# A change to a kernel

A Trainium2 kernel in raw Bass. Each change is traced through the code before it is run; then its result is given, and at the end why.

## The inputs

From the reference program:

~~~python
D_MODEL = 1024
BATCH = 1
SEQ = 256
DEPTH = 1
HEAD_DIM = 64
GRID_W = 64
NA_HEADS = 8
NA_KH_MAX = 8
NA_KW = 16
NA_QCB = NA_KW
NA_SPAN = 2 * NA_KW
SW_HEADS = 8
SW_KV_HEADS = 2
SW_WINDOW = 128
SW_BLOCK = 128
T5_BUCKETS = 32
T5_MAX_DIST = 128
FFN_HIDDEN = -(-8 * D_MODEL // (3 * 256)) * 256
A_W = NA_HEADS * HEAD_DIM
B_QW = SW_HEADS * HEAD_DIM
B_KVW = SW_KV_HEADS * HEAD_DIM
IN_WIDTHS = [A_W, A_W, A_W, B_QW, B_KVW, B_KVW, D_MODEL, D_MODEL]
IN_WIDTH = sum(IN_WIDTHS)
IN_SPLITS = list(np.cumsum(IN_WIDTHS)[:-1])
RMS_EPS = 1e-6
NEG_INF = -1e30
CHUNK = 64
MIX_WIDTH = D_MODEL
RET_WIDTH = MIX_WIDTH // 2
RWKV_WIDTH = MIX_WIDTH - RET_WIDTH
RET_HEADS = 4
RET_HEAD_DIM = RET_WIDTH // RET_HEADS
RWKV_HEAD_DIM = 64
RWKV_HEADS = RWKV_WIDTH // RWKV_HEAD_DIM
DECAY_LORA = 64
AAA_LORA = 64
GATE_LORA = 128
RWKV_COLS = 3 * RWKV_WIDTH + DECAY_LORA + AAA_LORA + GATE_LORA
IN_COLS = 4 * RET_WIDTH + RWKV_COLS
N_GROUPS = 4
EXPERTS_PER_GROUP = 8
TOP_K = 2
def setup_inputs(seed=0):
    out = dict(first_inputs(seed))
    for name, value in second_inputs(seed + 1).items():
        if name != "x":
            out[name + "_2"] = value
    return out
def setup_inputs(seed=0):
    import zlib
    import numpy as np
    out = dict(_drawn_inputs(seed))
    spreads = {}
    factors = {'q_norm_a': 3.502,
     'k_norm_a': 3.23,
     'q_norm_b': 4.144,
     'k_norm_b': 4.974,
     'sink_b': 6.514,
     't5_table': 3.097,
     'ret_gn_gain_2': 3.738,
     'rwkv_k_k_2': 3.939,
     'rwkv_gn_gain_2': 7.001,
     'norm2_gain_2': 2.877,
     'b_route_group_2': 8.0,
     'b_route_expert_2': 3.577,
     'final_norm_gain_2': 2.852}
    for name, (base, spread) in spreads.items():
        noise = np.random.default_rng([zlib.crc32(name.encode()), seed]).standard_normal(out[name].shape)
        drawn = base * np.exp(spread * noise) if base else spread * noise
        out[name] = __import__('jax').numpy.asarray(drawn.astype(out[name].dtype))
    for name, factor in factors.items():
        out[name] = (out[name] * factor).astype(out[name].dtype)
    return out
~~~

## The kernel

This version passes the check below. Parts that the changes do not touch are left out, as marked.

~~~python
from contextlib import ExitStack
import numpy as np
import concourse.bass as bass
from concourse import mybir
F32 = mybir.dt.float32
F32R = mybir.dt.float32r
I32 = mybir.dt.int32
ALU = mybir.AluOpType
ACT = mybir.ActivationFunctionType
AX = mybir.AxisListType.X
P = 128
T = 256
NT = T // P
# ... lines 14 to 16 left out
GRID_W = 64
# ... lines 18 to 21 left out
NQKV = 3 * A_W + 512 + 256
FFN = 2816
FFK = FFN // P
# ... lines 25 to 27 left out
RET_H, RET_D = 4, 128
RW_H = 8
CH = 64
NCH = T // CH
# ... lines 32 to 40 left out
SLOT = 4096
# ... lines 42 to 46 left out
    at, out = base, {}
# ... lines 48 to 56 left out
LM = layout(("M", 14 * 1024), ("fT", FTC * 257), ("RT", 2048), ("gap", 498), ("N", 4096), base=B0)
LE = layout(("G", 256), ("Gw", 256), ("GT", 256), ("sg", 512), ("h", 512), ("hT", 512), base=NQ * QUAD)
ARENA = max(L1["end"], LM["end"], LE["end"])
CHUNK = 2048
# ... lines 61 to 64 left out
W_NAT = (L1["nat"][0], L1["nat"][0] + NQKV)
W_PROB, W_PROBT, W_SPARE = (place(L1[n][0]) for n in ("prob", "probT", "spare"))
W_RING = (place(SLOT), place(SLOT + CHUNK), place(LM["M"][0] + CHUNK))
W_FFN = place(LF["end"])
# ... lines 69 to 75 stand in the diff
ROWS = layout(("sink", 8), ("brt", 36), ("ret_gn", 512), ("rw_gn", 512))
def constants():
    c = np.zeros((P, CST["end"]), np.float32)
    def put(name, a):
        lo, hi = CST[name]
        c[:, lo:hi] = np.asarray(a, np.float32).reshape(P, hi - lo)
# ... lines 82 to 92 left out
    put("mAd", (i < p) & (p // 16 == i // 16))
    put("m16T", (p < i) & (p // 32 == i // 32) & (p // 16 != i // 16))
    put("m32T", (p < i) & (p // 64 == i // 64) & (p // 32 != i // 32))
# ... lines 96 to 101 stand in the diff
    half = RET_D // 2
# ... lines 103 to 105 left out
    put("cos", tile(np.cos(ang)))
    put("sin", tile(np.sin(ang)))
# ... lines 108 to 111 left out
    first = dec[:, :P, :].transpose(1, 0, 2).reshape(P, -1)
# ... lines 113 to 125 left out
def plan_fills():
    f = []
    def add(who, *key):
        f.append((key, who))
# ... lines 130 to 161 left out
    for br in range(2):
# ... lines 163 to 185 left out
    for c in RW_ORDER:
        add("dve", "rw", c)
        if c == 6:
            add("act", "rb", 2)
        if c == 3:
            for k in ("z", "za"):
# ... lines 192 to 211 stand in the diff
    add("dve", "bonus")
# ... lines 213 to 234 left out
        for t, par in Y_AFTER.get(c, ()):
# ... lines 236 to 253 left out
RW_ORDER = (6, 2, 3, 0, 1, 4, 5)
# ... lines 255 to 258 left out
def build(nc, A, out):
# ... lines 260 to 266 left out
    last = {index[key] % 8 for key in (("rank", 0), ("rank", 1), ("count",))}
    MB = [b for b in range(8) if b not in last]
    MB += sorted(last)
    with ExitStack() as ctx:
        def sb(name, shape, dt=F32):
            return ctx.enter_context(nc.sbuf_tensor(name, shape, dt))
        def sem(name):
            return ctx.enter_context(nc.semaphore(name))
# ... lines 275 to 288 left out
        cols = sb("cols", [P, COLS["end"]])
        rows = sb("rows", [P, ROWS["end"]])
        lora = sb("lora", [P, 512])
# ... lines 292 to 298 stand in the diff
        psum = ctx.enter_context(nc.psum_tensor("psum", [P, 8, 512], F32))
        def area(lay, name, *shape, of=None):
            lo, hi = lay[name]
# ... lines 302 to 312 left out
        def con(name):
            lo, hi = CST[name]
            return cst[:, lo:hi]
        def colp(name, k=None):
            lo, hi = COLS[name]
            return cols[:, lo:hi] if k is None else cols[:, lo + k:lo + k + 1]
        def row(name):
            lo, hi = ROWS[name]
# ... lines 321 to 329 left out
        negmax, esink, sums = (st[:, 64 + 32 * n:96 + 32 * n] for n in range(3))
# ... lines 331 to 351 left out
        f_r, f_k, f_v = (fT[:, 4 * n:4 * n + 4, 1:257] for n in range(3))
# ... lines 353 to 358 stand in the diff
        rsc = (mslot(3), piece(M0 + 5 * 1024, 4, P))
# ... lines 360 to 367 left out
        AtP, frP = (f[:].rearrange("p (a k) t -> p a k t", a=2) for f in (featL, featT))
        ynat, ytmp = natl["A"], natl["B"]
        S = piece(LM["RT"][0], NCH, 4, 64)
        PC = sb("PC", [P, 4, NCH])
# ... lines 372 to 399 left out
        first_in = sem("first_in")
# ... lines 401 to 407 stand in the diff
        hT_lo = sem("hT_lo")
        filled = sem("psum_filled")
# ... lines 410 to 426 left out
        lerp_ready = sem("lerp_ready")
# ... lines 428 to 433 stand in the diff
        rw_ready = sem("rw_ready")
# ... lines 435 to 443 left out
        quad_in = [[sem(f"quad_in{n}_{k}") for k in range(4)] for n in range(NQ)]
# ... lines 445 to 449 left out
        padded = [sem(f"padded_{n}") for n in ("A", "r")]
# ... lines 451 to 469 left out
        RPB = rpb.shape[1]
        rpb_copies = nc.dram_tensor("rpb_copies", (8, GRID_W, RPB), F32, kind="Internal").ap()
# ... lines 472 to 490 left out
        for u in range(-(-FFK // 4)):
            kn = min(4, FFK - 4 * u)
# ... lines 493 to 507 left out
        for br in range(2):
# ... lines 509 to 521 left out
        def wview(name, part=0, of=None):
            n = uname[name]
# ... lines 524 to 575 stand in the diff
            if step == CHUNK // 2:
                return high[:].rearrange("p (k n) -> p k n", k=k), view, rounded
# ... lines 578 to 584 stand in the diff
        def lo_cols(g, k, lo, n):
            return chunks[g][1](ring_r)[:, k, lo:lo + n]
        def wait_chunk_read(eng, g):
            if chunk_last[g]:
                wait_filled(eng, *chunk_last[g])
            else:
# ... lines 591 to 601 stand in the diff
            eng.wait_ge(emptied[who_of[key]], turn[key] + 1)
        def bank(*key):
            return psum[:, index[key] % 8, :]
        class Steps:
            def __init__(self, eng, s):
                self.eng, self.sem, self.n, self.drains = eng, s, 0, 0
            def link(self, ins):
                ins.then_inc(self.sem, 1)
                self.n += 1
                self.eng.wait_ge(self.sem, self.n)
            def empty(self, who, ins, *key):
                assert who_of[key] == who and turn[key] == self.drains, (key, turn[key], self.drains)
                self.drains += 1
                ins.then_inc(emptied[who], 1)
                self.eng.wait_ge(emptied[who], self.drains)
# ... lines 617 to 625 left out
        def bc(ap, n):
            return ap.unsqueeze(len(ap.shape)).to_broadcast([*ap.shape, n])
        @block.sync
        def _(sp):
            for t in range(NT):
                nc.sync.dma_start(x[:, t, :], A["x"][t * P:(t + 1) * P, :]).then_inc(x_in[t], 16)
            for n, parts in enumerate(units):
# ... lines 633 to 638 left out
                if n == 0:
                    off, k, w, src = parts[0]
                    for h in range(2):
                        cols_ = slice(w // 2 * h, w // 2 * (h + 1))
                        nc.sync.dma_start(piece(off, k, w)[:, :, cols_], src[:, :, cols_]).then_inc((first_in, slot_in[0])[h], 16)
                    continue
                for off, k, w, src in parts:
                    nc.sync.dma_start(piece((n % NSLOT) * SLOT + off, k, w), src).then_inc(slot_in[n % NSLOT], 16)
# ... lines 647 to 657 left out
            def moe_stream(r, first):
                if first:
# ... lines 660 to 664 left out
                    wait_filled(sp, "wo2", 0, 1)
                    load_quad(0, 2, pieces=range(3))
                    wait_filled(sp, "wo2", 1, 0)
                    load_quad(0, 2, pieces=(3,))
                    wait_filled(sp, "wo2", 1, 1)
# ... lines 670 to 693 left out
        def _(pool):
# ... lines 695 to 701 left out
            for h in range(8):
                for half in range(2):
                    src = bass.AP(tensor=rpb_copies.tensor, offset=h * GRID_W * RPB + (5 - half) * 31 + 15,
                                  ap=[[RPB - 1, GRID_W], [31, 6], [1, GRID_W]])
                    nc.gpsimd.dma_start(biasA[64 * half:64 * half + 64, h], src).then_inc(biasA_in, 16)
            wait_emptied(pool, "t5")
            nc.gpsimd.dma_start(t5_copies, tb_sb.unsqueeze(1).to_broadcast([8, P, REL])).then_inc(t5_stored, 16)
# ... lines 709 to 717 stand in the diff
                pool.wait_ge(beside, 2 * n + 1)
# ... lines 719 to 729 left out
            wait_filled(pool, "wo2", 1, 1)
# ... lines 731 to 738 left out
            def link(ins):
                ins.then_inc(share_step, 1)
                steps[0] += 1
                pool.wait_ge(share_step, steps[0])
# ... lines 743 to 749 left out
        def _(pe):
            at = [0]
            def begin(*key):
                n = index[key]
                assert n == at[0], (key, n, at[0])
                at[0] += 1
                if n >= 8:
                    wait_emptied(pe, *fills[n - 8][0])
                return psum[:, n % 8, :]
            def end(ins):
                ins.then_inc(filled, 1)
            mm, tr = nc.tensor.matmul, nc.tensor.transpose
# ... lines 762 to 797 left out
            def project(key, name, c, first=False):
                b = begin(*key).rearrange("p (t n) -> p t n", t=NT)
                g = chunk_of[name, c]
                wait_split(pe, g)
                for t in range(NT):
                    ins = project_tile(b, g, t, first=first)
                end(ins)
# ... lines 805 to 818 left out
            def turn_qk(*names):
                for name in names:
                    s = ("qa", "ka", "qb", "kb").index(name)
                    for t in range(NT):
                        if name == "kb":
                            src = [kdup[:, t, kv, :] for kv in range(2)]
# ... lines 825 to 840 left out
            def scores(i):
                br, t, g = i // 4, i // 2 % 2, i % 2
                banks = [begin("S", i, par).rearrange("p (a k) -> p a k", a=2) for par in range(2)]
# ... lines 844 to 915 left out
            banks = {(t, n): begin("down", t, n) for n in range(2) for t in range(NT)}
# ... lines 917 to 932 left out
            def lora_up(name, lo, sem_, src):
# ... lines 934 to 940 left out
            for c in RW_ORDER:
# ... lines 942 to 944 left out
                if c == 3:
# ... lines 946 to 958 stand in the diff
                               lambda: pe.wait_ge(rot_ready, t + 1))
            for j in range(3):
                b = begin("rs", j)
                for name in ("q", "k"):
                    wait_emptied(pe, "rT", name, 1)
                if j < 2:
                    for a in range(2):
                        ins = mm(b[:, T * a:T * a + T], rkT[:, 2 * j + a, 0:P], rqT[:, 2 * j + a, :], start=True, stop=True)
                else:
# ... lines 968 to 974 stand in the diff
                for a in range(4):
                    for kt in range(t + 1):
                        lhs = rsc[0][:, a, t * P:(t + 1) * P] if kt == 0 else rsc[1][:, a, :]
# ... lines 978 to 984 stand in the diff
                    transposes(("natl", w, t), [src[w][:, k, t * P:(t + 1) * P] for k in range(4)],
                               lambda: pe.wait_ge(rw_ready, 1))
            b = begin("bonus")
# ... lines 988 to 992 left out
            def mat(name):
                lhs, rhs = sides[name]
                for t in range(NT):
                    for par in range(2):
                        b = begin("mat", name, t, par).rearrange("p (i q) -> p i q", i=4)
                        side_r = name in ("Arb", "Ark")
                        pe.wait_ge(padded[side_r], 2)
# ... lines 1000 to 1066 left out
            def outputs(t, par):
                b = begin("Y", t, par)
                for p2 in range(2):
                    wait_emptied(pe, "U", 2 * t + 1, p2)
                    wait_emptied(pe, "mat", "Ark", t, p2)
# ... lines 1072 to 1083 left out
            for c in range(NCH):
                t, ro = c // 2, 64 * (c % 2)
                tok = slice(CH * c, CH * c + CH)
                banks = [begin("U", c, par) for par in range(2)]
# ... lines 1088 to 1127 left out
                project_tile(ahead[c], chunk_of[("wo2", 0), c], 0)
# ... lines 1129 to 1134 left out
                project_tile(ahead[c], chunk_of[("wo2", 0), c], 1, range(DK // 2))
# ... lines 1136 to 1138 left out
                    end(project_tile(ahead[j], chunk_of[("wo2", 0), j], 1, range(DK // 2, DK)))
# ... lines 1140 to 1255 left out
        def _(act):
# ... lines 1257 to 1267 left out
            def root(lo, n, d, k):
                n_roots[0] += 1
                act.wait_ge(var_ready, n_roots[0])
                s = st[:, lo:lo + n]
                fn(s, s, ACT.Sqrt, scale=1.0 / d, bias=eps_col[:, k:k + 1]).then_inc(root_ready, 1)
# ... lines 1273 to 1349 left out
            first = {n: chunk_of[n, 0] for n in (("p1", 5), ("br", 0), ("wo", 0), ("ffn", 0), ("down", 0), ("rw", 3), ("p2", 0),
                                              ("wo2", 0))}
            root(*QK_SUMS[1], HD, 0)
            for i in range(9):
# ... lines 1354 to 1359 left out
                if i < 8:
# ... lines 1361 to 1375 left out
                    wait_filled(act, "p1", u, c)
# ... lines 1377 to 1398 left out
            squares(1, lambda t: wait_emptied(act, "wo", 1, 1))
# ... lines 1400 to 1402 left out
            for u in range(FFK // 2):
                high_part(first["ffn", 0] + 2 * u + 4)
                wait_emptied(act, "gate", u)
# ... lines 1406 to 1414 left out
            squares(2, lambda t: wait_emptied(act, "down", t, 1))
            high_part(first["rw", 3] + 2)
            for n, c in enumerate(RW_ORDER):
# ... lines 1418 to 1424 left out
                if c == 3:
                    for name, dst, bias in (("z", sw, "w0"), ("za", sa, "a0")):
                        for h in range(2):
                            wait_filled(act, name, h)
                            b = bank(name, h).rearrange("p (f t) -> p f t", f=2)
                            a.link(fn(dst[:, 2 * h, :], b[:, 0, :], ACT.Sigmoid, bias=colp(bias, 2 * h)))
                            empty(fn(dst[:, 2 * h + 1, :], b[:, 1, :], ACT.Sigmoid, bias=colp(bias, 2 * h + 1)), name, h)
# ... lines 1432 to 1440 stand in the diff
                    a.link(fn(Ein, Ls, ACT.Exp, scale=-DECAY))
                    fn(Eex, Le, ACT.Exp, scale=-DECAY).then_inc(decay_ready, 1)
            def ret_move(u, c):
                wait_filled(act, "p2", u, c)
                if 2 * u + c + 3 < 8:
                    high_part(first["p2", 0] + 2 * u + c + 3)
                lo = 512 * u + 256 * c
                b = bank("p2", u, c).rearrange("p (t n) -> p t n", t=NT)
                for t in range(NT):
                    ins = fn(retn[:, t, lo:lo + 256], b[:, t, :], ACT.Silu if u == 3 else ACT.Copy, scale=st[:, 4 + t:5 + t])
                    if t == 0:
                        a.link(ins)
                empty(ins, "p2", u, c)
# ... lines 1454 to 1472 stand in the diff
            for t in range(NT):
# ... lines 1474 to 1477 left out
            dst = {"P2": P2, "P4": P4, "P8T": P8T, "T16T": TT, "T32T": TT, "TT": TT, "Z1": Z, "Z2": Z}
# ... lines 1479 to 1516 left out
            squares(3, lambda t: wait_emptied(act, "wo2", 1, 1))
            for t in range(NT):
                wait_emptied(act, "logit", t)
                fn(xn[:, t, :].rearrange("p (k q) -> p k q", k=DK), x[:, t, :].rearrange("p (q k) -> p k q", k=DK), ACT.Copy,
                   scale=st[:, 6 + t:7 + t]).then_inc(xn_ready, 1)
# ... lines 1522 to 1548 left out
        def _(dve):
# ... lines 1550 to 1552 left out
            tt, ts, stt = nc.vector.tensor_tensor, nc.vector.tensor_scalar, nc.vector.scalar_tensor_tensor
            red = nc.vector.tensor_reduce
            roots = [0]
            def root(ins, ap, meanwhile=None):
                ins.then_inc(var_ready, 1)
                roots[0] += 1
                if meanwhile:
                    meanwhile()
                dve.wait_ge(root_ready, roots[0])
                link(nc.vector.reciprocal(ap, ap))
# ... lines 1563 to 1567 left out
            def norm():
                for t in range(NT):
                    ts(xn[:, t, :], x[:, t, :], inverse(0, t), None, ALU.mult).then_inc(xn_ready, 1)
# ... lines 1571 to 1581 left out
            def resid_low(n, j):
                highs[0] += 1
                dve.wait_ge(feat_hi, highs[0])
                v_, high, low = (ffn_v, *ffn_parts) if n == 1 else (featL, featR, featLR)
# ... lines 1586 to 1591 stand in the diff
                for t, h in places:
                    wait_filled(dve, "nt", 0, t, h)
                    gain = bc(colp("norm0")[:, 4 * h:4 * h + 4], P)
# ... lines 1595 to 1601 stand in the diff
                    tt(view(featLR, t, h), view(featL, t, h), view(featR, t, h).bitcast(F32), ALU.subtract).then_inc(feat_lo, 1)
# ... lines 1603 to 1608 left out
            for k, e in enumerate((EPS, 1e-5, 64e-5)):
                nc.vector.memset(eps_col[:, k:k + 1], e).then_inc(eps_ready, 1)
            dve.wait_ge(ident_in, 32)
# ... lines 1612 to 1618 stand in the diff
                sums_of = []
                for u, lo, H in units_:
                    wait_emptied(dve, "p1", u, 0 if u == 4 else 1)
# ... lines 1622 to 1625 left out
                    sums_of.append(s)
                    ins = red(s, tmp[:, :, 0:64 * H].rearrange("p t (h d) -> p t h d", h=H), AX, ALU.add)
# ... lines 1628 to 1634 stand in the diff
                    for t in range(NT):
                        s = s_both[:, t]
                        q3 = nat[:, t, lo:lo + 64 * H].rearrange("p (h d) -> p h d", h=H)
                        if u == 4:
                            dst = kdup[:, t].rearrange("p v (c d) -> p v c d", c=2)
                            tt(dst, q3.unsqueeze(2).to_broadcast([P, 2, 2, 64]), bc(bc(s, 2), 64), ALU.mult)                                .then_inc(qk_ready, 1)
# ... lines 1641 to 1653 stand in the diff
                    wait_filled(dve, "S", i, par)
# ... lines 1655 to 1670 left out
                    ts(m, m, -1.0, None, ALU.mult).then_inc(max_ready, 1)
            def weighted(i):
# ... lines 1673 to 1683 left out
                link(nc.vector.reciprocal(s, s))
                wait_filled(dve, "PV", i)
# ... lines 1686 to 1703 stand in the diff
                        dve.wait_ge(gates_ready, br + 1)
                        g = sig[:, t, 1024 * br + 512 * n:1024 * br + 512 * n + 512]
                        empty(tt(g, g, bank("br", br, n, t), ALU.mult), "br", br, n, t)
# ... lines 1707 to 1745 stand in the diff
                    xs = x[:, t, 512 * n:512 * n + 512]
                    empty(tt(xs, xs, bank("down", t, n), ALU.add), "down", t, n)
            for j in range(4):
# ... lines 1749 to 1758 stand in the diff
            def lerp(c0, n, diff=dtmp):
                cur = fT[:, c0:c0 + n, 1:257]
                link(tt(diff[:, 0:n, :], fT[:, c0:c0 + n, 0:256], cur, ALU.subtract))
                for c in range(n):
                    link(stt(fT[:, c0 + c, 1:257], diff[:, c, :], colp("mu", c0 + c), fT[:, c0 + c, 1:257],
# ... lines 1764 to 1807 stand in the diff
                wait_emptied(dve, "p2", 1, 1)
# ... lines 1809 to 1811 left out
                cos = con("cos")[:, 64 * t:64 * t + 64].unsqueeze(1).to_broadcast([P, 8, 64])
                sin = con("sin")[:, 64 * t:64 * t + 64].unsqueeze(1).to_broadcast([P, 8, 64])
                link(tt(w4[:, 0], x1, cos, ALU.mult))
                link(tt(w4[:, 1], x2, sin, ALU.mult))
                link(tt(w4[:, 2], x1, sin, ALU.mult))
# ... lines 1817 to 1822 stand in the diff
                lo = CST["dec"][0] + 512 * j
                empty(tt(dst, bank("rs", j), cst[:, lo:lo + 512], ALU.mult), "rs", j)
            def head_norm(y, work, H, src, emptied_key, after_mean=None, at_root=None):
# ... lines 1826 to 1837 left out
                    link(ins)
# ... lines 1839 to 1854 stand in the diff
                tt(y, y, retn[:, t, 1536:2048], ALU.mult).then_inc(mixed_ready, 1)
# ... lines 1856 to 1881 left out
            dst = {"P2T": P2T, "P4T": P4T}
            extra = {"Aak": (AakT, "mlt"), "Arb": (ArbT, "mle"), "Ark": (ArkT, "mle")}
            for name, who in INVERSE:
                if who == "dve":
                    for t in range(NT):
                        for par in range(2):
# ... lines 1888 to 1893 left out
                            else:
                                dve.wait_ge(x0_ready, 2 * t + par + 1)
# ... lines 1896 to 1902 stand in the diff
                r = slice(64 * (c % 2), 64 * (c % 2) + 64)
# ... lines 1904 to 1924 left out
            for t in range(NT):
# ... lines 1926 to 1928 left out
                head_norm(y, w, RW_H, y, None, *((first_lows, lambda: low_moved("mT", 1, 0)) if t else ()))
# ... lines 1930 to 1936 stand in the diff
                empty(tt(xs, xs, bank("wo2", n // 2, n % 2).rearrange("p (t n) -> p t n", t=NT), ALU.add), "wo2", n // 2, n % 2)
# ... lines 1938 to 1944 stand in the diff
# ... lines 1945 to 1963 left out
            first_max(one2, m2, lambda: tt(by_group(oh1), one1[:, :, 1:5], bc(chosen, 8), ALU.mult).then_inc(oh1_ready, 1))
# ... lines 1965 to 1975 left out
            nc.vector.reciprocal(w1, w1).then_inc(share_ready, 1)
# ... lines 1977 to 2015 left out
            with dve.If(most > CAP):
                with dve.Fori(1, ROUNDS) as r:
                    with dve.If(most > r * CAP):
                        ts(rank, rank, -float(CAP), None, ALU.add).then_inc(shifted, 1)
# ... lines 2020 to 2030 left out
            for t in range(NT):
                dve.wait_ge(rms_ready, NT * 4 + t + 1)
                s = st[:, 8 + t:9 + t]
                nc.vector.reciprocal(s, s).then_inc(factor_ready, 1)
# ... lines 2035 to 2039 left out
def kernel(**inputs):
# ... lines 2041 to 2044 left out
    two = lambda a: np.concatenate([a[0], a[0]])[:, None]
# ... lines 2046 to 2068 left out
    A = {k: nc.dram_tensor(f"in_{k}", a.shape, F32, kind="ExternalInput").ap() for k, a in arrays.items()}
# ... lines 2070 to 2073 left out
~~~

## The check

Each version is built for the chip and then run in the instruction-level simulator with its race detector on. The run must end, and the outputs must be finite and agree with the reference within bounds. A version can fail by a data race, a semaphore race, a deadlock, NaN or inf, wrong values, a read of memory that it has not written, or a refusal by the build. The simulator fills memory that was never written with NaN and refuses most reads of bytes that still belong to an earlier tile. The race detector takes semaphore waits and drains, with what follows from them, as order. Queue order serves between TensorE's matmuls and transposes, except in the row-tile case below; on another engine it does not order a compute instruction's write after an earlier compute instruction's read, whatever the distance. It also counts as data races, when nothing orders them, two engines on one PSUM bank and 32-partition quadrant, reads included; two matmuls from different row tiles of one tiling mode into one bank and quadrant; and two Pool instructions in which different Q7 cores both read or both write the same 16 partitions, the cores being counted from each operand's start partition. A wait on an engine's compute instruction covers its earlier compute instructions. Most reads of SBUF or PSUM bytes last written under another tensor's name are refused, padding included.

## Change 1, to the kernel above

~~~diff
--- before.py
+++ after.py
@@ -69,7 +69,7 @@
 assert LM["N"] == (W_PROBT[0], W_SPARE[0] + CHUNK) and L1["prob"][0] >= LF["end"] + 3 * CHUNK
 CST = layout(("ident", 128), ("reset", T), ("winm", 64), ("wina", 64), ("slot", CAP), ("desc", 8),
              ("mAdT", 128), ("mAd", 128), ("m16T", 128), ("m32T", 128), ("mlt", 128), ("mle", 128),
-             ("same", 128), ("sel", 2), ("before", 128), ("ones", 128), ("cos", 128), ("sin", 128),
+             ("same", 128), ("pick", 128), ("sel", 2), ("before", 128), ("ones", 128), ("cos", 128), ("sin", 128),
              ("dec", 1536))
 COLS = layout(("norm0", 8), ("norm1", 8), ("norm2", 8), ("norm3", 8), ("qa", 1), ("ka", 1), ("qb", 1), ("kb", 1),
               ("mu", FTC), ("w0", 4), ("a0", 4), ("k_k", 4), ("k_a", 4), ("r_k", 4))
@@ -96,6 +96,7 @@
     put("mlt", (p < i) & (p // 64 == i // 64))
     put("mle", (p <= i) & (p // 64 == i // 64))
     put("same", p // 64 == i // 64)
+    put("pick", (p % 16 == 0) & (p // 16 % 2 == i // 64))
     put("sel", p // 64 == np.arange(2)[None, :])
     put("before", p < i)
     put("ones", np.ones((P, P)))
@@ -192,20 +193,22 @@
                 for b in range(2):
                     add("act", k, b)
         if c == 0:
+            add("act", "ss")
+        if c == 4:
             for b in range(2):
-                add("act", "ss", b)
+                add("dve", "kn", b)
     for u in range(3):
         for c in range(2):
             add("act", "p2", u, c)
+    add("act", "p2", 3, 0)
     for s in ("q", "k"):
         for t in range(NT):
             add("act", "rT", s, t)
     for j in range(3):
         add("dve", "rs", j)
-    add("act", "p2", 3, 0)
+    add("act", "p2", 3, 1)
     for t in range(NT):
         add("dve", "ro", t)
-    add("act", "p2", 3, 1)
     for w in ("A", "B", "K", "V"):
         for t in range(NT):
             add("act", "natl", w, t)
@@ -292,7 +295,7 @@
         gup = sb("gup", [P, 512])
         wr = sb("wr", [P, DK, 36])
         t5b = sb("t5b", [33, 8])
-        st = sb("st", [P, 512])
+        st = sb("st", [P, 256])
         rt = sb("rt", [P, 1024])
         cnt = sb("cnt", [P, 2], I32)
         gain3 = sb("gain3", [P, DK])
@@ -353,6 +356,7 @@
         At, Bt = (piece(LM["RT"][0] + 1024 * n, 4, T) for n in range(2))
         natl = {w: piece(LM["N"][0] + 1024 * n, NT, 512) for n, w in enumerate("ABKV")}
         dtmp, kk, kk2, sw, sa, Ls, Le = (mslot(n) for n in range(7))
+        knorm = kk2[:, 0, :]
         Einv, Ein, Eex, kp, rk, BhT, KhT = sw, Ls, Le, kk2, dtmp, sa, kk2
         retn = piece(M0 + 7 * 1024, NT, 2048)
         rqT, rkT = (piece(M0 + n * 1024, 4, T) for n in (11, 6))
@@ -401,7 +405,7 @@
         slot_in = [sem(f"slot_in{n}") for n in range(NSLOT)]
         down_read = sem("down_read")
         hi_ready = sem("hi_ready")
-        lo_ready = {w: sem(f"lo_ready_{w}") for w in ("dve", "pool")}
+        lo_ready = sem("lo_ready")
         feat_hi = sem("feat_hi")
         feat_lo = sem("feat_lo")
         hT_hi = sem("hT_hi")
@@ -428,6 +432,7 @@
         lora_act = sem("lora_act")
         kk_ready = sem("kk_ready")
         kk2_ready = sem("kk2_ready")
+        kn_ready = sem("kn_ready")
         scan_ready = sem("scan_ready")
         decay_ready = sem("decay_ready")
         rot_ready = sem("rot_ready")
@@ -524,52 +529,48 @@
             off, k, w, _ = units[n][part]
             return piece((n % NSLOT) * SLOT + off, k, w, of=of)
         chunks, chunk_of, chunk_last = [], {}, []
-        def chunk(name, c, view, hi, last, by):
+        def chunk(name, c, view, hi, last):
             chunk_of[name, c] = len(chunks)
-            chunks.append((name, view, hi, by))
+            chunks.append((name, view, hi))
             chunk_last.append(last)
         def cols256(name, c):
             return lambda of: wview(name, 0, of)[:, :, 256 * c:256 * c + 256]
         ring = (*W_SIG, W_QK, W_SPARE)
         for n in range(9):
             u, c = n // 2, n % 2
-            chunk(("p1", u), c, cols256(("p1", u), c), ring[n % 4], ("p1", u, c), "dve")
+            chunk(("p1", u), c, cols256(("p1", u), c), ring[n % 4], ("p1", u, c))
         for n in range(8):
             u, c = 5 + n // 2, n % 2
-            chunk(("p1", u), c, cols256(("p1", u), c), (W_SPARE, W_NAT)[n % 2], ("p1", u, c), "pool" if n > 1 else "dve")
+            chunk(("p1", u), c, cols256(("p1", u), c), (W_SPARE, W_NAT)[n % 2], ("p1", u, c))
         ring = (W_SPARE, W_NAT, W_QK, W_PROB)
         for br in range(2):
             for c in range(2):
                 chunk(("br", br), c, lambda of, br=br, c=c: wview(("br", br), 0, of)[:, :, 512 * c:512 * c + 512], ring[2 * br + c],
-                      ("br", br, c, 1), "pool")
+                      ("br", br, c, 1))
         ring = (W_SPARE, W_NAT, W_FFN, W_PROB)
         for n in range(4):
-            chunk(("wo", n // 2), n % 2, cols256(("wo", n // 2), n % 2), ring[n], ("wo", n // 2, n % 2), "pool")
+            chunk(("wo", n // 2), n % 2, cols256(("wo", n // 2), n % 2), ring[n], ("wo", n // 2, n % 2))
         ring = (W_FFN, W_PROBT, W_PROB, W_SPARE)
         for n in range(FFK):
             u, c = n // 2, n % 2
-            chunk(("ffn", u), c, lambda of, u=u, c=c: wview(("ffn", u), c, of), ring[n % 4], (("gate", "up")[c], u),
-                  "pool" if n < 4 else "dve")
+            chunk(("ffn", u), c, lambda of, u=u, c=c: wview(("ffn", u), c, of), ring[n % 4], (("gate", "up")[c], u))
         for n in range(FFK // 2):
             chunk(("down", n // 2), n % 2, lambda of, n=n: wview(("down", n // 2), 0, of)[:, 2 * (n % 2):2 * (n % 2) + 2, :],
                   ring[(FFK + n) % 4],
-                  ("down", 1, 1) if n == FFK // 2 - 1 else None, "dve")
+                  ("down", 1, 1) if n == FFK // 2 - 1 else None)
         ring = (W_PROBT, W_SPARE, W_FFN)
         for n, c in enumerate(RW_ORDER):
-            chunk(("rw", c // 2), c % 2, cols256(("rw", c // 2), c % 2), ring[n % 3], ("rw", c), "dve" if n < 2 else "pool")
+            chunk(("rw", c // 2), c % 2, cols256(("rw", c // 2), c % 2), ring[n % 3], ("rw", c))
         for n in range(8):
-            chunk(("p2", n // 2), n % 2, cols256(("p2", n // 2), n % 2), ring[(n + len(RW_ORDER)) % 3], ("p2", n // 2, n % 2),
-                  "pool")
+            chunk(("p2", n // 2), n % 2, cols256(("p2", n // 2), n % 2), ring[(n + len(RW_ORDER)) % 3], ("p2", n // 2, n % 2))
         for n in range(4):
-            chunk(("wo2", n // 2), n % 2, cols256(("wo2", n // 2), n % 2), W_RING[n % 3], ("wo2", n // 2, n % 2), "dve")
-        before, lo_level, taken, made = [], [], {}, {"dve": 0, "pool": 0}
-        for g, (_, _, hi, by) in enumerate(chunks):
+            chunk(("wo2", n // 2), n % 2, cols256(("wo2", n // 2), n % 2), W_RING[n % 3], ("wo2", n // 2, n % 2))
+        before, taken = [], {}
+        for g, (_, _, hi) in enumerate(chunks):
             before.append(taken.get(hi))
             taken[hi] = g
-            made[by] += 1
-            lo_level.append(made[by])
         def hi_view(g):
-            _, view, hi, _ = chunks[g]
+            _, view, hi = chunks[g]
             view, rounded, high = view(arena), view(ring_r), hi_r[hi]
             k, n = view.shape[1], view.shape[2]
             step = hi[1] - hi[0]
@@ -578,7 +579,7 @@
             high = high[:].rearrange("p (a r) -> p a r", a=2)[:, :, 0:CHUNK // 2].rearrange("p a (k n) -> p a k n", n=n)
             return [high] + [w.rearrange("p (a k) n -> p a k n", a=2) for w in (view, rounded)]
         def hi_cols(g, k, lo, n):
-            _, view, hi, _ = chunks[g]
+            _, view, hi = chunks[g]
             at_ = k * view(arena).shape[2] + lo
             at_ = hi[at_ // (CHUNK // 2)] - hi[0] + at_ % (CHUNK // 2)
             return hi_r[hi][:, at_:at_ + n]
@@ -591,11 +592,7 @@
                 name, c = next(key for key, n in chunk_of.items() if n == g)
                 eng.wait_ge(down_read, 2 * name[1] + c + 1)
         def wait_split(eng, g):
-            eng.wait_ge(lo_ready[chunks[g][3]], lo_level[g])
-        def low_part(eng, tensor_tensor, g):
-            eng.wait_ge(hi_ready, g + 1)
-            high, view, low = hi_view(g)
-            tensor_tensor(low, view, high.bitcast(F32), ALU.subtract).then_inc(lo_ready[chunks[g][3]], 1)
+            eng.wait_ge(lo_ready, g + 1)
         def wait_filled(eng, *key):
             eng.wait_ge(filled, index[key] + 1)
         def wait_emptied(eng, *key):
@@ -709,9 +706,6 @@
             pool.wait_ge(t5_stored, 16)
             src = bass.AP(tensor=t5_copies.tensor, offset=P - 1, ap=[[REL - 1, P], [P * REL, 8], [1, EXT]])
             nc.gpsimd.dma_start(biasB, src).then_inc(biasB_in, 16)
-            for g, c in enumerate(chunks):
-                if c[3] == "pool":
-                    low_part(pool, nc.gpsimd.tensor_tensor, g)
             wait_filled(pool, "p2", 3, 1)
             for n, f in enumerate((AtP, frP)):
                 nc.gpsimd.memset(f[64:128, 0], 0.0).then_inc(beside, 1)
@@ -946,13 +940,24 @@
                     lora_up("z", 0, lora_act, tanh_w[:])
                     lora_up("za", 64, lerp_ready, fT[64:128, 12, 1:257])
                 if c == 0:
+                    b = begin("ss")
+                    pe.wait_ge(kk2_ready, 1)
+                    for f in range(4):
+                        ins = mm(b[32 * f:32 * f + 32, 0:T], con("same")[:, 0:P:4], kk2[:, f, :], start=True, stop=True,
+                                 skip_group_check=True)
+                    end(ins)
+                if c == 4:
                     for h in range(2):
-                        b = begin("ss", h)
-                        pe.wait_ge(kk2_ready, 1)
-                        end(mm(b, con("same"), kk2[:, 2 * h:2 * h + 2, :].rearrange("p a b -> p (a b)"), start=True, stop=True))
+                        b = begin("kn", h).rearrange("p (f t) -> p f t", f=2)
+                        pe.wait_ge(kn_ready, 1)
+                        for f in range(2):
+                            r = slice(32 * (2 * h + f), 32 * (2 * h + f) + 32)
+                            ins = mm(b[:, f, :], con("pick")[r], knorm[r], start=True, stop=True)
+                        end(ins)
             for u in range(3):
                 for c in range(2):
                     project(("p2", u, c), ("p2", u), c)
+            project(("p2", 3, 0), ("p2", 3), 0)
             for s, name in enumerate(("q", "k")):
                 for t in range(NT):
                     transposes(("rT", name, t), [retn[:, t, 512 * s + P * k:512 * s + P * (k + 1)] for k in range(4)],
@@ -968,7 +973,7 @@
                     for a in range(4):
                         ins = mm(b[:, P * a:P * a + P], rkT[:, a, P:T], rqT[:, a, P:T], start=True, stop=True)
                 end(ins)
-            project(("p2", 3, 0), ("p2", 3), 0)
+            project(("p2", 3, 1), ("p2", 3), 1)
             for t in range(NT):
                 b = begin("ro", t)
                 wait_emptied(pe, "rs", 2 * t if t else 1)
@@ -978,7 +983,6 @@
                         ins = mm(b[:, P * a:P * a + P], lhs, retn[:, kt, 1024 + P * a:1024 + P * (a + 1)],
                                  start=kt == 0, stop=kt == t)
                 end(ins)
-            project(("p2", 3, 1), ("p2", 3), 1)
             src = {"A": At, "B": BhT, "K": KhT, "V": f_v}
             for w in "ABKV":
                 for t in range(NT):
@@ -1432,9 +1436,8 @@
                     act.wait_ge(kk_ready, 1)
                     fn(kk2, kk, ACT.Square).then_inc(kk2_ready, 1)
                 if c == 0:
-                    for h in range(2):
-                        wait_filled(act, "ss", h)
-                        empty(fn(kk2[:, 2 * h:2 * h + 2, :].rearrange("p a b -> p (a b)"), bank("ss", h), ACT.Sqrt), "ss", h)
+                    wait_filled(act, "ss")
+                    empty(fn(knorm, bank("ss")[:, 0:T], ACT.Sqrt), "ss")
                 if c == 1:
                     act.wait_ge(scan_ready, 1)
                     a.link(fn(Einv, Ls, ACT.Exp, scale=DECAY))
@@ -1454,19 +1457,19 @@
             for u in range(3):
                 for c in range(2):
                     ret_move(u, c)
+            ret_move(3, 0)
             for name, dst in (("q", rqT), ("k", rkT)):
                 for t in range(NT):
                     wait_filled(act, "rT", name, t)
                     empty(fn(dst[:, :, t * P:(t + 1) * P], bank("rT", name, t).rearrange("p (k q) -> p k q", k=4), ACT.Copy),
                           "rT", name, t)
-            ret_move(3, 0)
-            for t in range(NT):
-                root(48, RET_H, RET_D, 1)
             ret_move(3, 1)
             for w in "ABKV":
                 for t in range(NT):
                     wait_filled(act, "natl", w, t)
                     empty(fn(natl[w][:, t, :], bank("natl", w, t), ACT.Copy), "natl", w, t)
+                if w in "BV":
+                    root(48, RET_H, RET_D, 1)
             for par in range(2):
                 r = slice(64 * par, 64 * par + 64)
                 fn(frP[r, par], f_r[r], ACT.Copy).then_inc(padded[1], 1)
@@ -1586,6 +1589,10 @@
                 cols_ = slice(2 * j, 2 * j + 2)
                 tt(low[:, cols_, :], v_[:, cols_, :], high[:, cols_, :].bitcast(F32), ALU.subtract).then_inc(feat_lo, 1)
             highs = [0]
+            def low_part(g):
+                dve.wait_ge(hi_ready, g + 1)
+                high, view, low = hi_view(g)
+                tt(low, view, high.bitcast(F32), ALU.subtract).then_inc(lo_ready, 1)
             def norm_T(*weights):
                 places = [(t, h) for t in range(NT) for h in range(2)]
                 view = lambda f, t, h: f[:, 4 * h:4 * h + 4, t * P:(t + 1) * P]
@@ -1595,7 +1602,7 @@
                     empty(tt(view(featL, t, h), bank("nt", 0, t, h).rearrange("p (k q) -> p k q", k=4), gain, ALU.mult),
                           "nt", 0, t, h)
                 for g in weights:
-                    low_part(dve, tt, g)
+                    low_part(g)
                 for t, h in places:
                     highs[0] += 1
                     dve.wait_ge(feat_hi, highs[0])
@@ -1612,7 +1619,7 @@
             norm()
             norm_T(0)
             for g in range(1, 6):
-                low_part(dve, tt, g)
+                low_part(g)
             tmp = area(L1, "prob", 4, 512)[:, 0:2, :]
             for units_, (s_lo, s_n), lows in zip((((0, 0, 8), (1, 512, 8)), ((3, 1536, 8), (4, 2048, 2))), QK_SUMS, ((6, 7), ())):
                 at = s_lo
@@ -1628,7 +1635,7 @@
                     if at < s_lo + s_n:
                         link(ins)
                         for g in lows:
-                            low_part(dve, tt, g)
+                            low_part(g)
                 root(ins, st[:, s_lo:s_lo + s_n])
                 for u, lo, H in units_:
                     s_both = sums_of.pop(0)
@@ -1641,13 +1648,13 @@
                         else:
                             tt(q3, q3, bc(s, 64), ALU.mult).then_inc(qk_ready, 1)
                 if lows:
-                    low_part(dve, tt, 8)
+                    low_part(8)
                     dve.wait_ge(params_in, PARAMS_IN)
                     dve.wait_ge(biasA_in, 16 * 16)
                     flat = biasA.rearrange("p h j k -> p (h j) k")
                     link(tt(flat, flat, con("winm").unsqueeze(1).to_broadcast([P, 48, 64]), ALU.mult))
                     link(tt(flat, flat, con("wina").unsqueeze(1).to_broadcast([P, 48, 64]), ALU.add))
-            low_part(dve, tt, chunk_of[("p1", 5), 0])
+            low_part(chunk_of[("p1", 5), 0])
             def softmax_in(i):
                 br, t, g = i // 4, i // 2 % 2, i % 2
                 for par in range(2):
@@ -1686,18 +1693,20 @@
                 dst = xn[:, t, 512 * br + 256 * g:512 * br + 256 * g + 256].rearrange("p (a b d) -> p a b d", a=2, b=2)
                 empty(tt(dst, bank("PV", i)[:, 0:256].rearrange("p (a b d) -> p a b d", a=2, b=2),
                          bc(s.rearrange("p (b a) -> p a b", b=2), 64), ALU.mult), "PV", i)
+            first = {n: chunk_of[n, 0] for n in (("p1", 5), ("br", 0), ("wo", 0), ("ffn", 0), ("down", 0), ("rw", 3), ("p2", 0))}
             for i in range(9):
                 if i == 4:
                     dve.wait_ge(biasB_in, 16)
                 if i < 8:
                     softmax_in(i)
-                if i == 0:
-                    low_part(dve, tt, chunk_of[("p1", 5), 1])
+                    low_part(first["p1", 5] + i + 1)
                 if i >= 1:
                     weighted(i - 1)
+            low_part(first["br", 0] + 1)
             for br in range(2):
                 if br == 1:
                     low_moved("oT", 1, 1)
+                    low_part(first["br", 0] + 3)
                 for n in range(2):
                     for t in range(NT):
                         wait_filled(dve, "br", br, n, t)
@@ -1707,39 +1716,49 @@
                         if br:
                             ya = sig[:, t, 512 * n:512 * n + 512]
                             tt(ya, ya, g, ALU.add).then_inc(y_ready, 1)
+                    if br:
+                        low_part(first["wo", 0] + n)
+                    elif n == 0:
+                        low_part(first["br", 0] + 2)
             for h in range(2):
                 for t in range(NT):
                     low_moved("yT", t, h)
-            first = {n: chunk_of[n, 0] for n in (("ffn", 0), ("down", 0), ("rw", 3))}
+            low_part(first["wo", 0] + 2)
             for n in range(4):
                 wait_filled(dve, "wo", n // 2, n % 2)
                 xs = x[:, :, 256 * n:256 * n + 256]
                 empty(tt(xs, xs, bank("wo", n // 2, n % 2).rearrange("p (t n) -> p t n", t=NT), ALU.add), "wo", n // 2, n % 2)
+                if n == 0:
+                    low_part(first["wo", 0] + 3)
                 if n >= 2:
                     resid_low(1, n - 2)
                 if n:
                     resid_gain(1, n - 1)
+                if n >= 2:
+                    low_part(first["ffn", 0] + n - 2)
             resid_gain(1, 3)
             for j in range(2, 4):
                 resid_low(1, j)
             diagonals(1)
+            for n in range(2, 4):
+                low_part(first["ffn", 0] + n)
             rows2 = inv_rows.unsqueeze(1).to_broadcast([P, 2, T])
             wait_emptied(dve, "rb", 1)
             for u in range(FFK // 2):
                 wait_filled(dve, "gate", u)
                 empty(tt(silu_t[:, u % 2, :].rearrange("p (f t) -> p f t", f=2), bank("gate", u).rearrange("p (f t) -> p f t", f=2),
                          rows2, ALU.mult), "gate", u)
-                low_part(dve, tt, first["ffn", 0] + 2 * u + 4)
+                low_part(first["ffn", 0] + 2 * u + 4)
                 wait_filled(dve, "up", u)
                 dve.wait_ge(silu_done, u + 1)
                 h = hTl[:, 2 * u:2 * u + 2, :]
                 empty(tt(h.rearrange("p f t -> p (f t)"), silu_t[:, u % 2, :], bank("up", u), ALU.mult), "up", u)
                 tt(h, h, rows2, ALU.mult).then_inc(h_scaled, 1)
-                low_part(dve, tt, first["ffn", 0] + 2 * u + 5)
+                low_part(first["ffn", 0] + 2 * u + 5)
                 dve.wait_ge(hT_hi, u + 1)
                 tt(hT_parts[1][:, 2 * u:2 * u + 2, :], h, hT_parts[0][:, 2 * u:2 * u + 2, :].bitcast(F32), ALU.subtract).then_inc(hT_lo, 1)
             for g in range(first["down", 0] + 4, first["rw", 3] + 1):
-                low_part(dve, tt, g)
+                low_part(g)
             for n in range(2):
                 for t in range(NT):
                     wait_filled(dve, "down", t, n)
@@ -1749,10 +1768,9 @@
                 resid_gain(2, j)
             for j in range(4):
                 resid_low(2, j)
-            low_part(dve, tt, first["rw", 3] + 1)
+            low_part(first["rw", 3] + 1)
             link(nc.vector.memset(fT[:, :, 0:1], 0.0))
             diagonals(2)
-            wait_emptied(dve, "rb", 2)
             def rw_move(c):
                 wait_filled(dve, "rw", c)
                 empty(tt(fT[:, 2 * c:2 * c + 2, 1:257], bank("rw", c).rearrange("p (f t) -> p f t", f=2), rows2, ALU.mult), "rw", c)
@@ -1764,44 +1782,57 @@
                              ALU.mult, ALU.add))
             def percol(name):
                 return bc(colp(name), T)
+            low_part(first["rw", 3] + 2)
+            wait_emptied(dve, "rb", 2)
             rw_move(6)
             lerp(12, 2)
             dve.sem_inc(lerp_ready, 1)
+            low_part(first["rw", 3] + 3)
             rw_move(2)
+            low_part(first["rw", 3] + 4)
             rw_move(3)
             lerp(4, 4)
             tt(kk, f_k, percol("k_k"), ALU.mult).then_inc(kk_ready, 1)
+            low_part(first["rw", 3] + 5)
             wait_emptied(dve, "z", 1)
             for c in range(4):
                 link(nc.vector.tensor_tensor_scan(Ls[:, c, :], con("reset"), sw[:, c, :], 0.0, ALU.mult, ALU.add))
             tt(Le, Ls, sw, ALU.subtract).then_inc(scan_ready, 1)
             rw_move(0)
+            low_part(first["rw", 3] + 6)
+            wait_emptied(dve, "ss")
+            link(ts(knorm, knorm, 1e-12, None, ALU.max))
+            nc.vector.reciprocal(knorm, knorm).then_inc(kn_ready, 1)
             wait_emptied(dve, "za", 1)
             for c in range(4):
                 link(ts(dtmp[:, c, :], sa[:, c, :], 1.0, colp("k_a", c), ALU.subtract, ALU.mult))
-            wait_emptied(dve, "ss", 1)
-            link(ts(kk2, kk2, 1e-12, None, ALU.max))
-            link(nc.vector.reciprocal(kk2, kk2))
-            link(tt(kk, kk, kk2, ALU.mult))
+            rw_move(1)
+            low_part(first["p2", 0])
+            rw_move(4)
+            for h in range(2):
+                wait_filled(dve, "kn", h)
+                ks = kk[:, 2 * h:2 * h + 2, :]
+                empty(tt(ks, ks, bank("kn", h).rearrange("p (f t) -> p f t", f=2), ALU.mult), "kn", h)
             link(stt(kp, dtmp, 1.0, f_k, ALU.add, ALU.mult))
             link(tt(sa, kk, sa, ALU.mult))
-            rw_move(1)
+            low_part(first["p2", 0] + 1)
+            rw_move(5)
             lerp(0, 4)
-            link(tt(rk, f_r, kp, ALU.mult))
-            link(tt(rk, rk, percol("r_k"), ALU.mult))
+            for c in range(4):
+                link(stt(rk[:, c, :], f_r[:, c, :], colp("r_k", c), kp[:, c, :], ALU.mult, ALU.mult))
+            low_part(first["p2", 0] + 2)
             dve.wait_ge(decay_ready, 1)
             link(nc.vector.tensor_copy(PC[:], Ein.rearrange("p f (c s) -> p f c s", c=NCH)[:, :, :, CH - 1]))
             link(stt(At, kk, -1.0, Eex, ALU.mult, ALU.mult))
+            low_part(first["p2", 0] + 3)
             link(tt(Bt, sa, Einv, ALU.mult))
             link(tt(f_k, kp, Einv, ALU.mult))
             link(tt(f_r, f_r, Ein, ALU.mult))
+            low_part(first["p2", 0] + 4)
             for dst, src in ((BhT, Bt), (KhT, f_k)):
-                for c in range(4):
-                    ins = tt(dst[:, c, :].rearrange("p (c s) -> p c s", c=NCH), src[:, c, :].rearrange("p (c s) -> p c s", c=NCH),
-                             bc(PC[:, c, :], CH), ALU.mult)
-                    link(ins)
-            rw_move(4)
-            rw_move(5)
+                by_chunk = lambda ap: ap.rearrange("p f (c s) -> p f c s", c=NCH)
+                link(tt(by_chunk(dst), by_chunk(src), bc(PC[:], CH), ALU.mult))
+            low_part(first["p2", 0] + 5)
             lerp(8, 4, kk)
             dve.sem_inc(rw_ready, 1)
             for t in range(NT):
@@ -1817,6 +1848,7 @@
                 link(tt(w4[:, 3], x2, cos, ALU.mult))
                 link(tt(x1, w4[:, 0], w4[:, 1], ALU.subtract))
                 tt(x2, w4[:, 2], w4[:, 3], ALU.add).then_inc(rot_ready, 1)
+                low_part(first["p2", 0] + 6 + t)
             for j in range(3):
                 wait_filled(dve, "rs", j)
                 dst = (rsc[0][:, 2 * j:2 * j + 2, :] if j < 2 else rsc[1]).rearrange("p a b -> p (a b)")
@@ -1839,16 +1871,16 @@
                 link(tt(work, y, y, ALU.mult))
                 root(red(q, per(work), AX, ALU.add), q, at_root)
                 link(tt(per(y), per(y), bc(q, d), ALU.mult))
+            wait_filled(dve, "p2", 3, 1)
+            for par in range(2):
+                r = slice(64 * par, 64 * par + 64)
+                nc.vector.tensor_copy(AtP[r, par], At[r]).then_inc(padded[0], 1)
             dve.wait_ge(rot_ready, NT)
             for t in range(NT):
                 wait_filled(dve, "ro", t)
                 y = xn[:, t, 0:512]
                 head_norm(y, xn[:, t, 512:1024], RET_H, bank("ro", t), ("ro", t))
                 link(tt(y, y, row("ret_gn"), ALU.mult))
-            wait_filled(dve, "p2", 3, 1)
-            for par in range(2):
-                r = slice(64 * par, 64 * par + 64)
-                nc.vector.tensor_copy(AtP[r, par], At[r]).then_inc(padded[0], 1)
             wait_emptied(dve, "p2", 3, 1)
             for t in range(NT):
                 y = xn[:, t, 0:512]
@@ -1896,7 +1928,7 @@
                                 empty(tt(flat(X), flat(X), bank(*key), ALU.add), *key)
                 if name == "X2":
                     for n in range(2):
-                        low_part(dve, tt, chunk_of[("wo2", 0), n])
+                        low_part(chunk_of[("wo2", 0), n])
                 for e in INV_EXTRA.get(name, ()):
                     mat(e, extra[e])
             for c in range(NCH):
@@ -1930,7 +1962,7 @@
                 link(tt(y, y, gnat[:, t, :], ALU.mult))
                 tt(xn[:, t, 512:1024], y, bonus_v[:, t, :], ALU.add).then_inc(mixed_ready, 1)
             low_moved("mT", 1, 1)
-            low_part(dve, tt, chunk_of[("wo2", 1), 0])
+            low_part(chunk_of[("wo2", 1), 0])
             for n in range(4):
                 wait_filled(dve, "wo2", n // 2, n % 2)
                 xs = x[:, :, 256 * n:256 * n + 256]
@@ -1938,7 +1970,7 @@
                 if n:
                     resid_gain(3, n - 1)
                 if n == 0:
-                    low_part(dve, tt, chunk_of[("wo2", 1), 1])
+                    low_part(chunk_of[("wo2", 1), 1])
             resid_gain(3, 3)
             flat5 = lambda m: m.rearrange("p t g e -> p (t g) e")
             link(nc.vector.memset(lg[:, :, 0, 0:4], NEG))
~~~

### Trace

1. The diff, in order.
   - `CST` gains "pick" (128 columns) and a `put`.
   - `plan_fills` replaces ("ss", 0/1) by one ACT-drained "ss" after c == 0 and adds two DVE-drained "kn" fills after c == 4. Both ("p2", 3, c) fills move earlier.
   - `st` shrinks from 512 to 256 columns.
   - `knorm = kk2[:, 0, :]` and the semaphore `kn_ready` are new.
   - `lo_ready` becomes one semaphore, the chunk tuples lose `by`, and Pool's `low_part` loop goes away.
   - PE gets new "ss" and "kn" matmuls and moved projections.
   - ACT takes one Sqrt into `knorm` and has moved `ret_move` and `root` calls.
   - DVE gets `low_part(g)` calls throughout, the new normalisation of `kk`, merged r_k and BhT/KhT instructions, moved `rw_move(1)`, `rw_move(4)` and `rw_move(5)`, and earlier `AtP` copies.

2. Constant "pick". The value is `(p % 16 == 0) & (p // 16 % 2 == i // 64)`. Row 0 is one for columns 0..63 and row 16 for columns 64..127. Row 32 has 32 // 16 % 2 = 0 and row 48 has 1. Every 32-row group therefore holds exactly two selecting rows. Shape [128, 128] suits `reshape(P, 128)`.

3. The "ss" values. The stationary operand `con("same")[:, 0:P:4]` is [128, 32], with columns i = 0, 4, ..., 124. Output row j sums partitions 0..63 for j < 16 and 64..127 for j >= 16. With f = 0..3 the outputs land on partitions 0..31, 32..63, 64..95 and 96..127, columns 0:256. So `knorm` row 32f holds head 2f and row 32f + 16 holds head 2f + 1. "pick" spreads those two rows over 64 output partitions each, which is the old per-head norm. The values agree.

4. Do the four "ss" matmuls clash? Each has K = 128, so all row groups take part and none sits in a separate row tile. Their outputs lie in four different quadrants. The Trainium skill (PSUM) says `first_mm` clears only the quadrants written and that column tiles on disjoint partitions may share a bank. `start=True` four times is harmless here. This place closes.

5. Life of `knorm`. ACT writes it over `kk2[:, 0, :]` only after `wait_filled(act, "ss")`, which follows the PE reads of `kk2`. DVE does `wait_emptied(dve, "ss")`, a linked max, then `reciprocal(knorm, knorm).then_inc(kn_ready, 1)`. PE waits with `pe.wait_ge(kn_ready, 1)`. `kp` (= `kk2`) is overwritten only after `wait_filled(dve, "kn", 1)`, which covers the PE reads. All bytes are written under the same tensor first.

6. The "kn" matmuls, h = 0. `begin("kn", 0)` gives one bank, viewed as [128, 2, 256].
   - f = 0: `r = slice(0, 32)`, `mm(b[:, 0, :], con("pick")[0:32], knorm[0:32], start=True, stop=True)`. K is 32 from partition 0, M is 128, and the output is bytes 0..1023 of the bank on partitions 0..127.
   - f = 1: `r = slice(32, 64)`, with operands starting at partition 32. The output is bytes 1024..2047 of the same bank, again on partitions 0..127.

   For h = 1 the slices are 64:96 and 96:128, into the next bank.

7. Is anything between the two matmuls of one bank? Both operands of each start at 32 * (2h + f), and the skill's TensorE page says the row tile follows the start partition of `lhsT`/`rhs`. They are row tiles 0 and 32 of the same K = 32 tiling mode. The wait on `kn_ready` stands before both, and `end(ins)` increments `filled` after the second alone. No semaphore orders f = 0 before f = 1. Disjoint columns do not help, because both outputs cover the same bank and all four quadrants. The PSUM page states that different row tiles may not access one bank at the same time and that software must synchronise them; it measured an error or wrong sums. The check names this pair as a race, and queue order is expressly not accepted across row tiles. The condition holds for h = 0 (tiles 0, 32) and h = 1 (tiles 64, 96).

8. Fill order around these. PE issues rw 4, kn 0, kn 1, rw 5. DVE drains `rw_move(4)`, kn 0, kn 1, `rw_move(5)`, and the plan's `add("dve", "rw", c)` precedes the kn entries for c == 4. `kn_ready` needs "ss" and `rw_move(0)`, both earlier in PE order. No cycle appears before the kn matmuls.

9. Low parts. `low_part` increments `lo_ready` in call order, so `wait_split` at g + 1 needs ascending g.
   - 0, 1..5, 6, 7, 8, 9 come first.
   - i = 0..7 gives 10..17, where 17 is ("br", 0) chunk 0.
   - Then br + 1 = 18, br + 2 = 19, br + 3 = 20, wo 21, 22, 23, 24, and ffn 25..28.
   - In the rw section, rw + 2..rw + 6 precede p2 + 0..p2 + 7.

   The order is monotone. One engine increments, so no mixed counts arise. ACT's `high_part` sequence is partly left out.

10. Moved roots. ACT issues `root(48, ...)` after natl B and natl V. By the plan, ro 0, ro 1, A0, A1, B0, B1, K0, K1, V0 makes V0 wait for ro 0 and V1 for ro 1. The ro 0 bank is drained before its root; ro 1 needs the root after B, whose fills do not depend on ro 1. V1 then follows. No cycle is seen.

11. `st` at 256 columns: printed uses reach 64 + 96 = 160, while the `QK_SUMS` bounds are left out. The merged BhT/KhT product uses a [P, 4, 4, 64] view of each side, and `PC` is [P, 4, NCH] broadcast to CH, which matches. The r_k change is the same product regrouped.

12. Weighing. The kn pair of step 7 meets the race condition on every schedule, at the first kn fill, well before any output is compared. Everything else traced closes or rests on unprinted lines. The forecast is a data race in PSUM between row tiles.

Verdict before the run: it fails with a data race (chance of passing: 5 in 100).

### Result

The version failed with a data race.

~~~text
PsumBankConflict: PSUM bank conflict (core 0): PE WRITE(psum) and the earlier PE WRITE(psum) both use PSUM bank 1, partitions 0-31, and nothing orders them: the earlier instruction is PE instruction #3060 and engine PE is only synchronized with PE instructions through #2963. PSUM collision: two Tensor Engine matmuls from different row tiles (stationary operands at SBUF partitions 0 and 32, tiling mode 32x128) write the same PSUM bank quadrant (partitions 0-127 and 0-127) without ordering. The PE array runs different row tiles of one tiling mode concurrently; on trn2 this is NRT error 1004 (PSUM_COLLISION) at 4 or more fp32 columns per matmul and silently wrong sums at 1-2 columns.
Prior Instruction I-4493 :  PE Matmult wait:S[kn_ready]>=1 out=[dt.float32@psum_set+512:[[4096, 128], [1, 256]]] in=[dt.float32@arena_set+14336:[[36864, 32], [1, 256]], dt.float32@cst_set+1448:[[3626, 32], [1, 128]]] start_tensor_calc=True stop_tensor_calc=True tile_size=(32, 128) tile_position=(0, 0) 
Current Instruction I-4494 :  PE Matmult out=[dt.float32@psum_set+768:[[4096, 128], [1, 256]]] in=[dt.float32@arena_set+1193984:[[36864, 32], [1, 256]], dt.float32@cst_set+117480:[[3626, 32], [1, 128]]] start_tensor_calc=True stop_tensor_calc=True tile_size=(32, 128) tile_position=(32, 0)  update:S[psum_filled]++1
~~~

## Trying a fix

Step 7 already found this. The message's I-4493 and I-4494 are the f = 0 and f = 1 matmuls of "kn", 0: stationary operands at partitions 0 and 32, columns 512 and 768 of `psum`, both in bank 1. This repair completes f = 0 before f = 1, and likewise for h = 1.

~~~diff
--- before.py
+++ after.py
@@ -953,4 +953,7 @@
                         for f in range(2):
                             r = slice(32 * (2 * h + f), 32 * (2 * h + f) + 32)
+                            if f:
+                                ins.then_inc(kn_ready, 1)
+                                pe.wait_ge(kn_ready, h + 2)
                             ins = mm(b[:, f, :], con("pick")[r], knorm[r], start=True, stop=True)
                         end(ins)
~~~

Each f = 0 matmul now increments `kn_ready`, and PE waits for 2 at h = 0 and 3 at h = 1 before the second row tile. DVE supplies the first count, and PE's increments follow a wait that counted it, so no semaphore race arises. `filled` keeps one increment per fill, and no space or semaphore is added. The moved projections, roots and low parts trace without a cycle, but left-out lines may hide a later fault. Chance of passing: 82 in 100.

The patched version passed the check.

The pass confirms that no race remains at either "kn" bank and that the rest of change 1, tested only as a whole, holds in the simulator; the patched version was not run on a chip. The patch cures the fault with one completion wait per bank, which orders the conflicting pair. It gives up overlap between row tiles and no part of the change. The printed code shows no other place to mend.

## Why change 1 failed

The deciding rule comes from the Trainium skill's page on PSUM: two row tiles of one tiling mode may not write one bank and quadrant without synchronisation. Before the change, each "ss" bank took a single matmul with K = 128, so it had no second row tile. A chip would be harmed too: that page measured error 1004 at four or more fp32 columns, and these matmuls have 256. This kernel on a chip is not run.

The trace in hindsight. The forecast of the trace was right, and step 7 decided it. The message reports the pair at row tiles 0 and 32; the 64 and 96 pair for h = 1 follows from the same code but was not reported. Step 9 left ACT's `high_part` order open, and step 11 the `QK_SUMS` bounds, both on left-out lines. The patched version keeps those parts, so its pass settles them for the simulator. It also bears out the findings of step 4 on "ss" and of step 10 on the moved roots.

To carry over. When a change adds matmuls that contract fewer than 128 partitions and whose operands start in different row tiles of one tiling mode, look for two that write one PSUM bank and quadrant. Something must order the earlier one's completion before the later one, such as a semaphore wait between them, even if their columns are disjoint.
